# A change to a kernel

A Trainium2 kernel in Tile. Each change is traced through the code before it is run; then its result is given, and at the end why.

## The inputs

From the reference program:

~~~python
D_MODEL = 1024
BATCH = 1
SEQ = 1024
DEPTH = 1
PLE_DIM = 256
POOL_GROUPS = 4
POOL_WIDTH = D_MODEL // 2
POOL_GROUP_DIM = POOL_WIDTH // POOL_GROUPS
POOL_WINDOWS = (2, 4, 8, 16)
MAX_WINDOW = 16
LRU_WIDTH = D_MODEL
LRU_HEADS = 8
LRU_HEAD_DIM = LRU_WIDTH // LRU_HEADS
CONV_WIDTH = 4
LRU_C = 8.0
N_BRANCHES = 2
D_FF = ((8 * D_MODEL // 3 + 255) // 256) * 256
RMS_EPS = 1e-6
IN_COLS = POOL_WIDTH + 2 * LRU_WIDTH + N_BRANCHES * D_MODEL
kernel_name = "hybrid_pool_rglru_gated_block"
_drawn_inputs = setup_inputs
def setup_inputs(seed: int = 0) -> dict:
    key = jax.random.key(seed)
    ks = jax.random.split(key, 32)
    f32 = jnp.float32
    nrm = lambda k, shape, fan_in: jax.random.normal(k, shape, f32) * (fan_in ** -0.5)
    gain = lambda k, shape: 1.0 + 0.02 * jax.random.normal(k, shape, f32)
    small = lambda k, shape: 0.02 * jax.random.normal(k, shape, f32)
    u = jax.random.uniform(ks[14], (DEPTH, LRU_WIDTH), f32, 0.9, 0.999)
    s = u ** (1.0 / LRU_C)
    lru_lambda = jnp.log(s) - jnp.log1p(-s)
    return {
        "x": jax.random.normal(ks[0], (BATCH, SEQ, D_MODEL), f32),
        "p": jax.random.normal(ks[1], (DEPTH, BATCH, SEQ, PLE_DIM), f32),
        "norm1_g": gain(ks[2], (DEPTH, D_MODEL)),
        "w_in": nrm(ks[3], (DEPTH, D_MODEL, IN_COLS), D_MODEL),
        "b_gate": small(ks[4], (DEPTH, N_BRANCHES, D_MODEL)),
        "pool_w": nrm(ks[5], (DEPTH, POOL_GROUPS, POOL_GROUP_DIM, POOL_GROUP_DIM), POOL_GROUP_DIM),
        "pool_scale": 1.0 + 0.1 * jax.random.normal(ks[6], (DEPTH, POOL_WIDTH), f32),
        "pool_proj": nrm(ks[7], (DEPTH, POOL_WIDTH, D_MODEL), POOL_WIDTH),
        "conv_w": nrm(ks[8], (DEPTH, CONV_WIDTH, LRU_WIDTH), CONV_WIDTH),
        "conv_b": small(ks[9], (DEPTH, LRU_WIDTH)),
        "w_rg": nrm(ks[10], (DEPTH, LRU_HEADS, LRU_HEAD_DIM, LRU_HEAD_DIM), LRU_HEAD_DIM),
        "b_rg": small(ks[11], (DEPTH, LRU_HEADS, LRU_HEAD_DIM)),
        "w_ig": nrm(ks[12], (DEPTH, LRU_HEADS, LRU_HEAD_DIM, LRU_HEAD_DIM), LRU_HEAD_DIM),
        "b_ig": small(ks[13], (DEPTH, LRU_HEADS, LRU_HEAD_DIM)),
        "lru_lambda": lru_lambda,
        "lru_proj": nrm(ks[15], (DEPTH, LRU_WIDTH, D_MODEL), LRU_WIDTH),
        "w_out": nrm(ks[16], (DEPTH, D_MODEL, D_MODEL), D_MODEL),
        "norm2_g": gain(ks[17], (DEPTH, D_MODEL)),
        "w_ffn_in": nrm(ks[18], (DEPTH, D_MODEL, 2 * D_FF), D_MODEL),
        "w_ffn_out": nrm(ks[19], (DEPTH, D_FF, D_MODEL), D_FF),
        "ple_norm_g": gain(ks[20], (DEPTH, D_MODEL)),
        "w_ple_gate": nrm(ks[21], (DEPTH, D_MODEL, D_MODEL), D_MODEL),
        "w_ple_proj": nrm(ks[22], (DEPTH, PLE_DIM, D_MODEL), PLE_DIM),
        "final_g": gain(ks[23], (D_MODEL,)),
    }
def setup_inputs(seed=0):
    import zlib
    import numpy as np
    out = dict(_drawn_inputs(seed))
    spreads = {}
    factors = {'norm1_g': 5.045,
     'b_gate': 8.0,
     'b_rg': 8.0,
     'b_ig': 8.0,
     'norm2_g': 4.582,
     'ple_norm_g': 8.0,
     'final_g': 2.904}
    for name, (base, spread) in spreads.items():
        noise = np.random.default_rng([zlib.crc32(name.encode()), seed]).standard_normal(out[name].shape)
        drawn = base * np.exp(spread * noise) if base else spread * noise
        out[name] = __import__('jax').numpy.asarray(drawn.astype(out[name].dtype))
    for name, factor in factors.items():
        out[name] = (out[name] * factor).astype(out[name].dtype)
    return out
~~~

## The kernel

This version passes the check below.

~~~python
from contextlib import ExitStack
import concourse.bass as bass
import concourse.tile as tile
from concourse import mybir
from concourse._compat import with_exitstack
F32 = mybir.dt.float32
F32R = mybir.dt.float32r
AF = mybir.ActivationFunctionType
ALU = mybir.AluOpType
ET = mybir.EngineType
P = 128
D = 1024
T = 1024
H = 512
KD = D // P
DFF = 2816
NJ = DFF // P
PLE = 256
KP = PLE // P
NG = 4
NH = 8
EPS = 1e-6
LRU_C = 8.0
WSLOT = KD * P
FF_BLOCKS = ((0, 6), (6, 12), (12, 17), (17, 22))
C_G1, C_BG, C_PS, C_CW, C_CB, C_BR, C_BI, C_LAM, C_G2, C_G3, C_GF = (
    0, 8, 24, 28, 60, 68, 76, 84, 92, 100, 108)
NCONST = 116
@with_exitstack
def hybrid_block(ctx: ExitStack, tc: tile.TileContext, xT, pT, vec, w_in, w_rgig, w_pool,
                 w_pproj, w_lru, w_out, w_fin, w_fout, w_pg, w_pp, outT):
    nc = tc.nc
    act, dve, pool, pe = nc.scalar, nc.vector, nc.gpsimd, nc.tensor
    cp = ctx.enter_context(tc.tile_pool(name="cp", bufs=1))
    wp = ctx.enter_context(tc.tile_pool(name="wp", bufs=1))
    ap_ = ctx.enter_context(tc.tile_pool(name="ap", bufs=1))
    pp = ctx.enter_context(tc.tile_pool(name="pp", bufs=4, space=bass.MemoryType.PSUM))
    ctx.enter_context(tc.manual_schedule(engines={ET.PE, ET.SP}))
    NA = 42
    def at(name, dt=F32):
        return ap_.tile([P, T], dt, name=name, tag="a", bufs=NA)
    def ps():
        return pp.tile([P, T], F32, name="ps", tag="ps")
    cv = cp.tile([P, NCONST], F32, name="cv")
    nc.sync.dma_start(cv, vec)
    ones = cp.tile([P, P], F32, name="ones")
    pool.memset(ones, 1.0 / D)
    epsc = cp.tile([P, 1], F32, name="epsc")
    pool.memset(epsc, EPS)
    icnt = cp.tile([P, 16], F32, name="icnt")
    for t in range(16):
        pool.memset(icnt[:, t:t + 1], 1.0 / (t + 1))
    def col(base, i):
        return cv[:, base + i:base + i + 1]
    def split_l(dst, x, h):
        dve.tensor_tensor(dst, x, h.bitcast(F32), ALU.subtract)
    def split(x, name):
        h = at(name + "h", F32R)
        lo = at(name + "l", F32R)
        act.copy(h, x)
        split_l(lo, x, h)
        return h, lo
    def split_scaled(x, scale, name):
        h = at(name + "h", F32R)
        lo = at(name + "l", F32R)
        act.activation(h, x, AF.Copy, scale=scale)
        dve.scalar_tensor_tensor(lo, x, scale, h.bitcast(F32), ALU.mult, ALU.subtract)
        return h, lo
    order = []
    ready = {}
    state = {"next": 0}
    def load_next():
        key, src, kk = order[state["next"]]
        state["next"] += 1
        raw = wp.tile([P, WSLOT], F32, name="wr", tag="wr", bufs=2)
        wh = wp.tile([P, WSLOT], F32R, name="wh", tag="wh", bufs=3)
        wl = wp.tile([P, WSLOT], F32R, name="wl", tag="wl", bufs=3)
        n = kk * P
        nc.sync.dma_start(raw[:, :n], src)
        act.copy(wh[:, :n], raw[:, :n])
        split_l(wl[:, :n], raw[:, :n], wh[:, :n])
        ready[key] = (wh, wl)
    def weights(key):
        while key not in ready:
            load_next()
        ahead = 2
        idx = next(i for i, o in enumerate(order) if o[0] == key)
        while state["next"] < len(order) and state["next"] <= idx + ahead:
            load_next()
        return ready.pop(key)
    def mm(out, w, xs, k0=0, wcol=None):
        wh, wl = w
        n = len(xs)
        for k, (xh, xl) in enumerate(xs):
            c = (k0 + k) * P
            a, b = wh[:, c:c + P], wl[:, c:c + P]
            for wt, xt, first, last in ((a, xh, k == 0, False), (a, xl, False, False),
                                        (b, xh, False, k == n - 1)):
                for s in (0, H):
                    pe.matmul(out[:, s:s + H], wt, xt[:, s:s + H], start=first, stop=last)
    def add_square(x, ss, first, name):
        if first:
            act.activation(ss, x, AF.Square)
        else:
            sq = at("sq" + name)
            act.activation(sq, x, AF.Square)
            dve.tensor_add(ss, ss, sq)
    def rstd_of(ss, name):
        m = ps()
        for s in (0, H):
            pe.matmul(m[:, s:s + H], ones, ss[:, s:s + H], start=True, stop=True)
        r = at("r" + name)
        t = at("rt" + name)
        act.activation(t, m, AF.Sqrt, bias=epsc)
        dve.reciprocal(r, t)
        dve.tensor_mul(t, r, r)
        dve.scalar_tensor_tensor(t, m, EPS, t, ALU.add, ALU.mult)
        dve.tensor_scalar(t, t, -0.5, 1.5, ALU.mult, ALU.add)
        dve.tensor_mul(r, r, t)
        return r
    ZP, ZL, ZG, ZS = 0, 4, 12, 20
    order += [(("in", ZL + c), w_in[ZL + c], KD) for c in (0, 1)]
    for c in range(NH):
        order.append((("in", ZG + c), w_in[ZG + c], KD))
        if c + 2 < NH:
            order.append((("in", ZL + c + 2), w_in[ZL + c + 2], KD))
        order.append((("rgig", c), w_rgig[c], 2))
    order += [(("in", ZS + 8), w_in[ZS + 8], KD), (("in", ZS + 9), w_in[ZS + 9], KD)]
    for m in range(KD):
        order.append((("lru", m), w_lru[m], KD))
        if m + 2 < KD:
            order.append((("in", ZS + 8 + m + 2), w_in[ZS + 8 + m + 2], KD))
    order += [(("in", ZP + g), w_in[ZP + g], KD) for g in range(NG)]
    order += [(("in", ZS), w_in[ZS], KD), (("pool", 0), w_pool, NG), (("in", ZS + 1), w_in[ZS + 1], KD)]
    for m in range(KD):
        order.append((("pproj", m), w_pproj[m], NG))
        if m + 2 < KD:
            order.append((("in", ZS + m + 2), w_in[ZS + m + 2], KD))
    order += [(("out", m), w_out[m], KD) for m in range(KD)]
    ff_seq = []
    for b, (j0, j1) in enumerate(FF_BLOCKS):
        for j in range(j0, j1):
            if not (b > 0 and j == j0):
                ff_seq.append(("g", j))
            ff_seq.append(("u", j))
        if b + 1 < len(FF_BLOCKS):
            ff_seq.append(("g", j1))
        ff_seq += [("o", b, m) for m in range(KD)]
    for it in ff_seq:
        if it[0] == "g":
            order.append((it, w_fin[it[1]], KD))
        elif it[0] == "u":
            order.append((it, w_fin[NJ + it[1]], KD))
        else:
            j0, j1 = FF_BLOCKS[it[1]]
            order.append((it, w_fout[it[2], :, j0 * P:j1 * P], j1 - j0))
    for m in range(KD):
        order += [(("pp", m), w_pp[m], KP), (("pg", m), w_pg[m], KD)]
    ss = at("ss1")
    xs = []
    for k in range(KD):
        xk = at("x")
        nc.sync.dma_start(xk, xT[k])
        if k == 0:
            load_next()
            load_next()
        xs.append(split_scaled(xk, col(C_G1, k), "xg"))
        add_square(xk, ss, k == 0, "1")
    lam = cv[:, C_LAM:C_LAM + NH]
    sc = cp.tile([P, 8, NH], F32, name="sc")
    e_, d_, s_, s2, acc, mx, nsp, psp = (sc[:, i, :] for i in range(8))
    act.activation(e_, lam, AF.Abs)
    act.activation(e_, e_, AF.Exp, scale=-1.0)
    dve.tensor_scalar(d_, e_, 2.0, None, ALU.add)
    dve.reciprocal(d_, d_)
    dve.tensor_mul(s_, e_, d_)
    dve.tensor_mul(s2, s_, s_)
    dve.tensor_scalar(acc, s2, 1.0 / 17, 1.0 / 15, ALU.mult, ALU.add)
    for q in (13, 11, 9, 7, 5, 3, 1):
        dve.tensor_mul(acc, acc, s2)
        dve.tensor_scalar(acc, acc, 1.0 / q, None, ALU.add)
    dve.tensor_mul(acc, acc, s_)
    dve.tensor_scalar(mx, lam, -1.0, 0.0, ALU.mult, ALU.max)
    dve.scalar_tensor_tensor(acc, acc, 2.0, mx, ALU.mult, ALU.add)
    dve.tensor_scalar(nsp, acc, -LRU_C, None, ALU.mult)
    dve.tensor_scalar(psp, acc, LRU_C, None, ALU.mult)
    def z_of(key):
        z = ps()
        mm(z, weights(key), xs)
        return z
    zl_ps = {}
    w01 = [weights(("in", ZL + c)) for c in (0, 1)]
    for c in (0, 1):
        zl_ps[c] = ps()
    for k in range(KD):
        xh, xl = xs[k]
        for c in (0, 1):
            wh, wl = w01[c]
            a, b = wh[:, k * P:(k + 1) * P], wl[:, k * P:(k + 1) * P]
            for wt, xt, first, last in ((a, xh, k == 0, False), (a, xl, False, False),
                                        (b, xh, False, k == KD - 1)):
                for s in (0, H):
                    pe.matmul(zl_ps[c][:, s:s + H], wt, xt[:, s:s + H], start=first, stop=last)
    rstd1 = rstd_of(ss, "1")
    def conv(c):
        z = at("zl")
        dve.tensor_mul(z, zl_ps.pop(c), rstd1)
        xc = at("xc")
        dve.tensor_scalar(xc, z, col(C_CW, 3 * NH + c), col(C_CB, c), ALU.mult, ALU.add)
        for j in (2, 1, 0):
            d = 3 - j
            dve.scalar_tensor_tensor(xc[:, d:], z[:, :T - d], col(C_CW, j * NH + c), xc[:, d:],
                                     ALU.mult, ALU.add)
        return xc, split(xc, "xc")
    ys = []
    xcs = {}
    for c in range(NH):
        xcs[c] = conv(c) if c < 2 and c not in xcs else xcs[c]
        zg = z_of(("in", ZG + c))
        gl = at("gl")
        dve.tensor_mul(gl, zg, rstd1)
        act.activation(gl, gl, AF.Gelu_apprx_tanh)
        if c + 2 < NH:
            zl_ps[c + 2] = z_of(("in", ZL + c + 2))
        xc, xcp = xcs.pop(c)
        w = weights(("rgig", c))
        pr, pi = ps(), ps()
        mm(pr, w, [xcp], 0)
        mm(pi, w, [xcp], 1)
        if c + 1 < NH and c + 1 not in xcs:
            xcs[c + 1] = conv(c + 1)
        r = at("r")
        ig = at("ig")
        act.activation(r, pr, AF.Sigmoid, bias=col(C_BR, c))
        act.activation(ig, pi, AF.Sigmoid, bias=col(C_BI, c))
        th = at("th")
        act.activation(th, r, AF.Tanh, scale=psp[:, c:c + 1])
        act.activation(r, r, AF.Exp, scale=nsp[:, c:c + 1])
        q = at("q")
        act.activation(q, r, AF.Square)
        dve.scalar_tensor_tensor(th, q, 1.0, th, ALU.add, ALU.mult)
        dve.tensor_scalar(th, th, 0.0, None, ALU.max)
        act.activation(th, th, AF.Sqrt)
        pool.memset(th[:, 0:1], 1.0)
        dve.tensor_mul(ig, ig, xc)
        dve.tensor_mul(ig, ig, th)
        h = at("h")
        dve.tensor_tensor_scan(h, r, ig, 0.0, ALU.mult, ALU.add)
        dve.tensor_mul(gl, gl, h)
        ys.append(split(gl, "y"))
    def gate(i):
        z = z_of(("in", ZS + i))
        g = at("g")
        dve.tensor_mul(g, z, rstd1)
        act.activation(g, g, AF.Sigmoid, bias=col(C_BG, i))
        return g
    g1 = {m: gate(8 + m) for m in (0, 1)}
    t1 = []
    for m in range(KD):
        y = ps()
        mm(y, weights(("lru", m)), ys)
        g = g1.pop(m)
        dve.tensor_mul(g, g, y)
        t1.append(g)
        if m + 2 < KD:
            g1[m + 2] = gate(8 + m + 2)
    mixed = []
    pooled = []
    for gi in range(NG):
        w = 2 << gi
        zp_ps = z_of(("in", ZP + gi))
        z = at("zp")
        dve.tensor_mul(z, zp_ps, rstd1)
        cur = z
        for i in range(gi + 1):
            d = 1 << i
            nxt = at("ws")
            pool.tensor_copy(nxt[:, :d], cur[:, :d])
            dve.tensor_add(nxt[:, d:], cur[:, d:], cur[:, :T - d])
            cur = nxt
        dve.tensor_mul(cur[:, :w], cur[:, :w], icnt[:, :w])
        dve.tensor_sub(cur[:, :w], cur[:, :w], z[:, :w])
        dve.scalar_tensor_tensor(cur[:, w:], cur[:, w:], 1.0 / w, z[:, w:], ALU.mult, ALU.subtract)
        pooled.append(split(cur, "pl"))
    g0 = {0: gate(0)}
    wpl = weights(("pool", 0))
    g0[1] = gate(1)
    for gi in range(NG):
        mx_ps = ps()
        mm(mx_ps, wpl, [pooled[gi]], gi)
        mixed.append(split_scaled(mx_ps, col(C_PS, gi), "mx"))
    ms = []
    for m in range(KD):
        y = ps()
        mm(y, weights(("pproj", m)), mixed)
        g = g0.pop(m)
        dve.tensor_mul(g, g, y)
        dve.tensor_add(g, g, t1[m])
        ms.append(split(g, "m"))
        if m + 2 < KD:
            g0[m + 2] = gate(m + 2)
    hs, vs = [], []
    ss2 = at("ss2")
    for m in range(KD):
        o = ps()
        w = weights(("out", m))
        xk = at("xr")
        nc.sync.dma_start(xk, xT[m])
        mm(o, w, ms)
        dve.tensor_add(xk, xk, o)
        hs.append(xk)
        vs.append(split_scaled(xk, col(C_G2, m), "v"))
        add_square(xk, ss2, m == 0, "2")
    rstd2 = None
    fs, sg = {}, {}
    ss3 = None
    v2 = []
    for it in ff_seq:
        o = ps()
        if it[0] in "gu":
            mm(o, weights(it), vs)
            if rstd2 is None:
                rstd2 = rstd_of(ss2, "2")
            j = it[1]
            a = at("ff")
            dve.tensor_mul(a, o, rstd2)
            if it[0] == "g":
                act.activation(a, a, AF.Silu)
                sg[j] = a
            else:
                dve.tensor_mul(a, a, sg.pop(j))
                fs[j] = split(a, "f")
        else:
            _, b, m = it
            j0, j1 = FF_BLOCKS[b]
            mm(o, weights(it), [fs[j] for j in range(j0, j1)])
            dve.tensor_add(hs[m], hs[m], o)
            if b == len(FF_BLOCKS) - 1:
                v2.append(split_scaled(hs[m], col(C_G3, m), "v2"))
                if m == 0:
                    ss3 = at("ss3")
                add_square(hs[m], ss3, m == 0, "3")
    pls = []
    for k in range(KP):
        pk = at("pk")
        nc.sync.dma_start(pk, pT[k])
        pls.append(split(pk, "p"))
    ss4 = at("ss4")
    rstd3 = None
    for m in range(KD):
        e = ps()
        mm(e, weights(("pp", m)), pls)
        z = ps()
        mm(z, weights(("pg", m)), v2)
        if rstd3 is None:
            rstd3 = rstd_of(ss3, "3")
        g = at("pg")
        dve.tensor_mul(g, z, rstd3)
        act.activation(g, g, AF.Sigmoid)
        dve.tensor_mul(g, g, e)
        dve.tensor_add(hs[m], hs[m], g)
        add_square(hs[m], ss4, m == 0, "4")
    rstd4 = rstd_of(ss4, "4")
    for m in range(KD):
        dve.scalar_tensor_tensor(hs[m], hs[m], col(C_GF, m), rstd4, ALU.mult, ALU.mult)
        nc.sync.dma_start(outT[m], hs[m])
def kernel(**inputs):
    import numpy as np
    import concourse.bacc as bacc
    from concourse.bass_utils import run_bass_kernel_spmd
    a = {k: np.asarray(v) for k, v in inputs.items()}
    def cols(v):
        return v.reshape(-1, P).T
    def tiles(w):
        k, m = w.shape
        return np.ascontiguousarray(
            w.reshape(k // P, P, m // P, P).transpose(2, 1, 0, 3)).reshape(m // P, P, k)
    vec = np.concatenate([
        cols(a["norm1_g"][0]), cols(a["b_gate"][0].reshape(-1)), cols(a["pool_scale"][0]),
        cols(a["conv_w"][0].reshape(-1)), cols(a["conv_b"][0]), cols(a["b_rg"][0].reshape(-1)),
        cols(a["b_ig"][0].reshape(-1)), cols(a["lru_lambda"][0]), cols(a["norm2_g"][0]),
        cols(a["ple_norm_g"][0]), cols(a["final_g"])], axis=1)
    arrays = {
        "xT": a["x"][0].T.reshape(KD, P, T),
        "pT": a["p"][0, 0].T.reshape(KP, P, T),
        "vec": vec,
        "w_in": tiles(a["w_in"][0]),
        "w_rgig": np.concatenate([a["w_rg"][0], a["w_ig"][0]], axis=2),
        "w_pool": a["pool_w"][0].transpose(1, 0, 2).reshape(P, NG * P),
        "w_pproj": tiles(a["pool_proj"][0]),
        "w_lru": tiles(a["lru_proj"][0]),
        "w_out": tiles(a["w_out"][0]),
        "w_fin": tiles(a["w_ffn_in"][0]),
        "w_fout": tiles(a["w_ffn_out"][0]),
        "w_pg": tiles(a["w_ple_gate"][0]),
        "w_pp": tiles(a["w_ple_proj"][0]),
    }
    arrays = {k: np.ascontiguousarray(v) for k, v in arrays.items()}
    nc = bacc.Bacc("TRN2", target_bir_lowering=False, num_devices=1)
    args = [nc.dram_tensor(k, v.shape, F32, kind="ExternalInput").ap() for k, v in arrays.items()]
    args.append(nc.dram_tensor("outT", (KD, P, T), F32, kind="ExternalOutput").ap())
    with tile.TileContext(nc) as tc:
        hybrid_block(tc, *args)
    r = run_bass_kernel_spmd(nc, [arrays], core_ids=[0])
    got = np.asarray(r.results[0]["outT"])
    return np.ascontiguousarray(got.reshape(D, T).T).reshape(1, T, D)
~~~

## The check

Each version is built for the chip and then run in the instruction-level simulator with its race detector on. The run must end, and the outputs must be finite and agree with the reference within bounds. A version can fail by a data race, a semaphore race, a deadlock, NaN or inf, wrong values, a read of memory that it has not written, or a refusal by the build. The simulator fills memory that was never written with NaN and refuses most reads of bytes that still belong to an earlier tile. Tile gives a tile its slot at its first write; tiles of one tag take their slots in the order in which the code first writes them, while other ready work may be reordered; a deadlock over slots is found when the kernel is built.

## Change 1, to the kernel above

~~~diff
--- before.py
+++ after.py
@@ -22,6 +22,8 @@
 EPS = 1e-6
 LRU_C = 8.0
 WSLOT = KD * P
+NHOLD = 4
+SPLIT = 512
 FF_BLOCKS = ((0, 6), (6, 12), (12, 17), (17, 22))
 C_G1, C_BG, C_PS, C_CW, C_CB, C_BR, C_BI, C_LAM, C_G2, C_G3, C_GF = (
     0, 8, 24, 28, 60, 68, 76, 84, 92, 100, 108)
@@ -35,18 +37,22 @@
     wp = ctx.enter_context(tc.tile_pool(name="wp", bufs=1))
     ap_ = ctx.enter_context(tc.tile_pool(name="ap", bufs=1))
     pp = ctx.enter_context(tc.tile_pool(name="pp", bufs=4, space=bass.MemoryType.PSUM))
-    ctx.enter_context(tc.manual_schedule(engines={ET.PE, ET.SP}))
-    NA = 42
+    ctx.enter_context(tc.manual_schedule(engines={ET.PE, ET.SP, ET.DVE, ET.Activation, ET.Pool}))
+    NA = 43
     def at(name, dt=F32):
         return ap_.tile([P, T], dt, name=name, tag="a", bufs=NA)
     def ps():
         return pp.tile([P, T], F32, name="ps", tag="ps")
     cv = cp.tile([P, NCONST], F32, name="cv")
-    nc.sync.dma_start(cv, vec)
+    act.dma_start(cv, vec)
+    mean = cp.tile([P, 1], F32, name="mean")
+    pool.memset(mean, 1.0 / D)
     ones = cp.tile([P, P], F32, name="ones")
-    pool.memset(ones, 1.0 / D)
-    epsc = cp.tile([P, 1], F32, name="epsc")
-    pool.memset(epsc, EPS)
+    pool.memset(ones, 1.0)
+    ident = cp.tile([P, P], F32, name="ident")
+    pool.memset(ident, 1.0)
+    pool.affine_select(ident, ident, pattern=[[-1, P]], compare_op=ALU.is_equal, fill=0.0, base=0,
+                       channel_multiplier=1)
     icnt = cp.tile([P, 16], F32, name="icnt")
     for t in range(16):
         pool.memset(icnt[:, t:t + 1], 1.0 / (t + 1))
@@ -66,19 +72,26 @@
         act.activation(h, x, AF.Copy, scale=scale)
         dve.scalar_tensor_tensor(lo, x, scale, h.bitcast(F32), ALU.mult, ALU.subtract)
         return h, lo
+    held = {("pg", m) for m in range(KD - NHOLD, KD)}
     order = []
     ready = {}
     state = {"next": 0}
     def load_next():
         key, src, kk = order[state["next"]]
         state["next"] += 1
+        n = kk * P
         raw = wp.tile([P, WSLOT], F32, name="wr", tag="wr", bufs=2)
-        wh = wp.tile([P, WSLOT], F32R, name="wh", tag="wh", bufs=3)
-        wl = wp.tile([P, WSLOT], F32R, name="wl", tag="wl", bufs=3)
-        n = kk * P
-        nc.sync.dma_start(raw[:, :n], src)
-        act.copy(wh[:, :n], raw[:, :n])
-        split_l(wl[:, :n], raw[:, :n], wh[:, :n])
+        if key in held:
+            wh, wl = at("hwh", F32R), at("hwl", F32R)
+        else:
+            wh = wp.tile([P, WSLOT], F32R, name="wh", tag="wh", bufs=3)
+            wl = wp.tile([P, WSLOT], F32R, name="wl", tag="wl", bufs=3)
+        c = n // 2 if state["next"] <= 2 else n
+        for a in range(0, n, c):
+            (act if c < n else nc.sync).dma_start(raw[:, a:a + c], src[:, a:a + c])
+        for a in range(0, n, c):
+            act.copy(wh[:, a:a + c], raw[:, a:a + c])
+            split_l(wl[:, a:a + c], raw[:, a:a + c], wh[:, a:a + c])
         ready[key] = (wh, wl)
     def weights(key):
         while key not in ready:
@@ -88,16 +101,19 @@
         while state["next"] < len(order) and state["next"] <= idx + ahead:
             load_next()
         return ready.pop(key)
-    def mm(out, w, xs, k0=0, wcol=None):
+    def mm(out, w, xs, k0=0, t0=0, t1=T, hook=None):
         wh, wl = w
         n = len(xs)
         for k, (xh, xl) in enumerate(xs):
+            if hook is not None and k == hook[0]:
+                hook[1]()
             c = (k0 + k) * P
             a, b = wh[:, c:c + P], wl[:, c:c + P]
             for wt, xt, first, last in ((a, xh, k == 0, False), (a, xl, False, False),
                                         (b, xh, False, k == n - 1)):
-                for s in (0, H):
-                    pe.matmul(out[:, s:s + H], wt, xt[:, s:s + H], start=first, stop=last)
+                for s in range(t0, t1, H):
+                    e = min(s + H, t1)
+                    pe.matmul(out[:, s - t0:e - t0], wt, xt[:, s:e], start=first, stop=last)
     def add_square(x, ss, first, name):
         if first:
             act.activation(ss, x, AF.Square)
@@ -105,19 +121,37 @@
             sq = at("sq" + name)
             act.activation(sq, x, AF.Square)
             dve.tensor_add(ss, ss, sq)
-    def rstd_of(ss, name):
-        m = ps()
-        for s in (0, H):
-            pe.matmul(m[:, s:s + H], ones, ss[:, s:s + H], start=True, stop=True)
-        r = at("r" + name)
-        t = at("rt" + name)
-        act.activation(t, m, AF.Sqrt, bias=epsc)
-        dve.reciprocal(r, t)
-        dve.tensor_mul(t, r, r)
-        dve.scalar_tensor_tensor(t, m, EPS, t, ALU.add, ALU.mult)
-        dve.tensor_scalar(t, t, -0.5, 1.5, ALU.mult, ALU.add)
-        dve.tensor_mul(r, r, t)
-        return r
+    class Rstd:
+        def __init__(self, ss, t0=0, t1=T):
+            self.ss, self.t0, self.t1, self.n = ss, t0, t1, (t1 - t0) // P
+        def sums(self):
+            n = self.n
+            self.ps = m = ps()
+            for i in range(n):
+                t = self.t0 + i * P
+                pe.matmul(m[:, i:i + 1], self.ss[:, t:t + P], mean, start=True, stop=True)
+            sm = cp.tile([P, 3, 8], F32, name="sm", tag="sm", bufs=2)
+            v, r, t = (sm[:, i, :n] for i in range(3))
+            dve.tensor_scalar(v, m[:, :n], EPS, None, ALU.add)
+            act.activation(t, v, AF.Sqrt)
+            dve.reciprocal(r, t)
+            dve.tensor_mul(t, r, r)
+            dve.tensor_mul(t, t, v)
+            dve.tensor_scalar(t, t, -0.5, 1.5, ALU.mult, ALU.add)
+            dve.tensor_mul(r, r, t)
+            self.diag = at("diag")
+            dve.tensor_tensor(
+                self.diag[:, :n * P].rearrange("p (n x) -> p n x", n=n),
+                ident.rearrange("p (o x) -> p o x", o=1).broadcast_to([P, n, P]),
+                r.rearrange("p (n o) -> p n o", o=1).broadcast_to([P, n, P]), ALU.mult)
+        def spread(self):
+            n = self.n * P
+            rep = at("rstd")
+            for c in range(0, n, H):
+                e = min(c + H, n)
+                pe.matmul(self.ps[:, c:e], ones, self.diag[:, c:e], start=True, stop=True)
+            act.copy(rep[:, self.t0:self.t1], self.ps[:, :n])
+            return rep
     ZP, ZL, ZG, ZS = 0, 4, 12, 20
     order += [(("in", ZL + c), w_in[ZL + c], KD) for c in (0, 1)]
     for c in range(NH):
@@ -155,17 +189,21 @@
             j0, j1 = FF_BLOCKS[it[1]]
             order.append((it, w_fout[it[2], :, j0 * P:j1 * P], j1 - j0))
     for m in range(KD):
-        order += [(("pp", m), w_pp[m], KP), (("pg", m), w_pg[m], KD)]
+        order += [(("pg", m), w_pg[m], KD), (("pp", m), w_pp[m], KP)]
     ss = at("ss1")
     xs = []
+    xks = []
     for k in range(KD):
         xk = at("x")
         nc.sync.dma_start(xk, xT[k])
-        if k == 0:
-            load_next()
-            load_next()
-        xs.append(split_scaled(xk, col(C_G1, k), "xg"))
-        add_square(xk, ss, k == 0, "1")
+        xks.append(xk)
+    load_next()
+    load_next()
+    for k in range(KD):
+        xs.append(split_scaled(xks[k], col(C_G1, k), "xg"))
+        if k > 0:
+            add_square(xks[k - 1], ss, k == 1, "1")
+    add_square(xks[KD - 1], ss, False, "1")
     lam = cv[:, C_LAM:C_LAM + NH]
     sc = cp.tile([P, 8, NH], F32, name="sc")
     e_, d_, s_, s2, acc, mx, nsp, psp = (sc[:, i, :] for i in range(8))
@@ -201,60 +239,110 @@
                                         (b, xh, False, k == KD - 1)):
                 for s in (0, H):
                     pe.matmul(zl_ps[c][:, s:s + H], wt, xt[:, s:s + H], start=first, stop=last)
-    rstd1 = rstd_of(ss, "1")
-    def conv(c):
+    def conv_first(c):
         z = at("zl")
         dve.tensor_mul(z, zl_ps.pop(c), rstd1)
         xc = at("xc")
-        dve.tensor_scalar(xc, z, col(C_CW, 3 * NH + c), col(C_CB, c), ALU.mult, ALU.add)
+        act.activation(xc, z, AF.Identity, scale=col(C_CW, 3 * NH + c), bias=col(C_CB, c))
+        return z, xc
+    def conv_taps(c, z, xc):
         for j in (2, 1, 0):
             d = 3 - j
             dve.scalar_tensor_tensor(xc[:, d:], z[:, :T - d], col(C_CW, j * NH + c), xc[:, d:],
                                      ALU.mult, ALU.add)
-        return xc, split(xc, "xc")
+    def gates(c, pr, pi):
+        r, ig, th, q = at("r"), at("ig"), at("th"), at("q")
+        act.activation(r, pr, AF.Sigmoid, bias=col(C_BR, c))
+        act.activation(ig, pi, AF.Sigmoid, bias=col(C_BI, c))
+        act.activation(th, r, AF.Tanh, scale=psp[:, c:c + 1])
+        act.activation(r, r, AF.Exp, scale=nsp[:, c:c + 1])
+        act.activation(q, r, AF.Square)
+        return r, ig, th, q
     ys = []
+    gls = {}
     xcs = {}
+    chain = None
+    def slot_a(c, product):
+        nonlocal chain
+        nxt = c + 1 if c + 1 < NH else None
+        if nxt is not None:
+            z, xcn = conv_first(nxt)
+        if chain is not None:
+            r, ig, th, q = gates(c - 1, *chain)
+            xc = xcs.pop(c - 1)[0]
+        if nxt is not None:
+            conv_taps(nxt, z, xcn)
+        if chain is not None:
+            dve.tensor_mul(ig, ig, xc)
+            dve.scalar_tensor_tensor(th, q, 1.0, th, ALU.add, ALU.mult)
+            dve.tensor_scalar(th, th, 0.0, None, ALU.max)
+            chain = (r, ig, th)
+        if nxt is not None:
+            xcs[nxt] = (xcn, split(xcn, "xc"))
+        product()
+    def slot_b(c, product, evacuate):
+        nonlocal chain
+        if chain is not None:
+            r, ig, th = chain
+            act.activation(th, th, AF.Sqrt)
+            pool.memset(th[:, 0:1], 1.0)
+            dve.tensor_mul(ig, ig, th)
+            dve.tensor_tensor_scan(ig, r, ig, 0.0, ALU.mult, ALU.add)
+        product()
+        evacuate()
+        if chain is not None:
+            gl = gls.pop(c - 1)
+            dve.tensor_mul(gl, gl, ig)
+            ys.append(split(gl, "y"))
+            chain = None
+    def gelu(c, z):
+        gl = at("gl")
+        dve.tensor_mul(gl, z, rstd1)
+        act.activation(gl, gl, AF.Gelu_apprx_tanh)
+        gls[c] = gl
+    norm1 = Rstd(ss)
+    rstd1 = None
     for c in range(NH):
-        xcs[c] = conv(c) if c < 2 and c not in xcs else xcs[c]
-        zg = z_of(("in", ZG + c))
-        gl = at("gl")
-        dve.tensor_mul(gl, zg, rstd1)
-        act.activation(gl, gl, AF.Gelu_apprx_tanh)
-        if c + 2 < NH:
-            zl_ps[c + 2] = z_of(("in", ZL + c + 2))
-        xc, xcp = xcs.pop(c)
+        hold = {}
+        def product_a(c=c, hold=hold):
+            hold["z"] = z_of(("in", ZG + c))
+        def product_b(c=c):
+            if c + 2 < NH:
+                zl_ps[c + 2] = z_of(("in", ZL + c + 2))
+        if c == 0:
+            z0 = ps()
+            mm(z0, weights(("in", ZG)), xs, hook=(1, norm1.sums))
+            rstd1 = norm1.spread()
+            z, xc0 = conv_first(0)
+            conv_taps(0, z, xc0)
+            xcs[0] = (xc0, split(xc0, "xc"))
+            hold["z"] = z0
+            z, xc1 = conv_first(1)
+            product_b()
+            conv_taps(1, z, xc1)
+            xcs[1] = (xc1, split(xc1, "xc"))
+            gelu(0, z0)
+        else:
+            slot_a(c, product_a)
+            slot_b(c, product_b, lambda: gelu(c, hold["z"]))
         w = weights(("rgig", c))
         pr, pi = ps(), ps()
-        mm(pr, w, [xcp], 0)
-        mm(pi, w, [xcp], 1)
-        if c + 1 < NH and c + 1 not in xcs:
-            xcs[c + 1] = conv(c + 1)
-        r = at("r")
-        ig = at("ig")
-        act.activation(r, pr, AF.Sigmoid, bias=col(C_BR, c))
-        act.activation(ig, pi, AF.Sigmoid, bias=col(C_BI, c))
-        th = at("th")
-        act.activation(th, r, AF.Tanh, scale=psp[:, c:c + 1])
-        act.activation(r, r, AF.Exp, scale=nsp[:, c:c + 1])
-        q = at("q")
-        act.activation(q, r, AF.Square)
-        dve.scalar_tensor_tensor(th, q, 1.0, th, ALU.add, ALU.mult)
-        dve.tensor_scalar(th, th, 0.0, None, ALU.max)
-        act.activation(th, th, AF.Sqrt)
-        pool.memset(th[:, 0:1], 1.0)
-        dve.tensor_mul(ig, ig, xc)
-        dve.tensor_mul(ig, ig, th)
-        h = at("h")
-        dve.tensor_tensor_scan(h, r, ig, 0.0, ALU.mult, ALU.add)
-        dve.tensor_mul(gl, gl, h)
-        ys.append(split(gl, "y"))
+        mm(pr, w, [xcs[c][1]], 0)
+        mm(pi, w, [xcs[c][1]], 1)
+        chain = (pr, pi)
     def gate(i):
         z = z_of(("in", ZS + i))
         g = at("g")
         dve.tensor_mul(g, z, rstd1)
         act.activation(g, g, AF.Sigmoid, bias=col(C_BG, i))
         return g
-    g1 = {m: gate(8 + m) for m in (0, 1)}
+    g1 = {}
+    def gate_of(m):
+        def product():
+            g1[m] = gate(8 + m)
+        return product
+    slot_a(NH, gate_of(0))
+    slot_b(NH, gate_of(1), lambda: None)
     t1 = []
     for m in range(KD):
         y = ps()
@@ -315,12 +403,21 @@
     fs, sg = {}, {}
     ss3 = None
     v2 = []
+    pls = []
     for it in ff_seq:
+        if it == ("o", len(FF_BLOCKS) - 2, 0):
+            for k in range(KP):
+                pk = at("pk")
+                nc.sync.dma_start(pk, pT[k])
+                pls.append(split(pk, "p"))
         o = ps()
         if it[0] in "gu":
-            mm(o, weights(it), vs)
             if rstd2 is None:
-                rstd2 = rstd_of(ss2, "2")
+                norm2 = Rstd(ss2)
+                mm(o, weights(it), vs, hook=(4, norm2.sums))
+                rstd2 = norm2.spread()
+            else:
+                mm(o, weights(it), vs)
             j = it[1]
             a = at("ff")
             dve.tensor_mul(a, o, rstd2)
@@ -340,30 +437,51 @@
                 if m == 0:
                     ss3 = at("ss3")
                 add_square(hs[m], ss3, m == 0, "3")
-    pls = []
-    for k in range(KP):
-        pk = at("pk")
-        nc.sync.dma_start(pk, pT[k])
-        pls.append(split(pk, "p"))
     ss4 = at("ss4")
+    norm3 = Rstd(ss3)
     rstd3 = None
-    for m in range(KD):
+    wple = {}
+    def ple(m, t0, t1, hook=None):
+        nonlocal rstd3
+        n = t1 - t0
+        if m not in wple:
+            wple[m] = weights(("pg", m)), weights(("pp", m))
+        wg, we = wple[m]
+        z = ps()
+        mm(z, wg, v2, 0, t0, t1, hook)
+        if rstd3 is None:
+            rstd3 = norm3.spread()
         e = ps()
-        mm(e, weights(("pp", m)), pls)
-        z = ps()
-        mm(z, weights(("pg", m)), v2)
-        if rstd3 is None:
-            rstd3 = rstd_of(ss3, "3")
-        g = at("pg")
-        dve.tensor_mul(g, z, rstd3)
+        mm(e, we, pls, 0, t0, t1)
+        g = at("pg")[:, :n]
+        hm = hs[m][:, t0:t1]
+        dve.tensor_mul(g, z[:, :n], rstd3[:, t0:t1])
         act.activation(g, g, AF.Sigmoid)
-        dve.tensor_mul(g, g, e)
-        dve.tensor_add(hs[m], hs[m], g)
-        add_square(hs[m], ss4, m == 0, "4")
-    rstd4 = rstd_of(ss4, "4")
-    for m in range(KD):
-        dve.scalar_tensor_tensor(hs[m], hs[m], col(C_GF, m), rstd4, ALU.mult, ALU.mult)
-        nc.sync.dma_start(outT[m], hs[m])
+        dve.tensor_mul(g, g, e[:, :n])
+        dve.tensor_add(hm, hm, g)
+        if m == 0:
+            act.activation(ss4[:, t0:t1], hm, AF.Square)
+        else:
+            sq = at("sq4")[:, :n]
+            act.activation(sq, hm, AF.Square)
+            dve.tensor_add(ss4[:, t0:t1], ss4[:, t0:t1], sq)
+    def finish(norm, t0, t1):
+        rstd4 = norm.spread()
+        for m in range(KD):
+            hm = hs[m][:, t0:t1]
+            dve.scalar_tensor_tensor(hm, hm, col(C_GF, m), rstd4[:, t0:t1], ALU.mult, ALU.mult)
+            nc.sync.dma_start(outT[m, :, t0:t1], hm)
+    for m in range(KD - NHOLD):
+        ple(m, 0, T, (4, norm3.sums) if m == 0 else None)
+    for m in range(KD - NHOLD, KD):
+        ple(m, 0, SPLIT)
+    first, second = Rstd(ss4, 0, SPLIT), Rstd(ss4, SPLIT, T)
+    for m in range(KD - NHOLD, KD):
+        ple(m, SPLIT, T, (5, first.sums) if m == KD - NHOLD else None)
+        if m == KD - NHOLD + 1:
+            finish(first, 0, SPLIT)
+    second.sums()
+    finish(second, SPLIT, T)
 def kernel(**inputs):
     import numpy as np
     import concourse.bacc as bacc
~~~

### Trace

1. Hunks in order.
 - Constants: adds `NHOLD = 4`, `SPLIT = 512`.
 - Setup: all five engines under manual order; `NA` 42 to 43; `cv` loaded from the Activation queue; new `mean`, `ident`; `ones` now 1.0.
 - `load_next`: every key keeps "wr" (2); for `wh` and `wl`, keys in `held` take two slots of tag "a" and others keep "wh" (3), "wl" (3); first two loads are cut in halves.
 - `mm`: column range `t0:t1` and a hook. `Rstd` replaces `rstd_of`: PSUM tag "ps", `sm`, `diag`, `rstd`.
 - `order`: `pg` before `pp`. Inputs: eight `x` tiles loaded first.
 - LRU loop: split into `slot_a`/`slot_b`, in-place scan.
 - FFN: `pls` loaded earlier, `norm2` hooked at k=4.
 - Tail: `ple` in column ranges, `wple` cache, `finish` per half.

2. SBUF total. Tag "a" is 43 × 4096 = 176128 bytes; weights are (2+3+3) × 4096 = 32768; together 208896. Usable space is about 208 KiB (about 212,800), so about 3,900 remain. The constants: cv 464, mean 4, ones 512, ident 512, icnt 64, sc 256, sm 2 × 96 = 192, in all 2004 bytes, about 2048 if each is rounded to 32. It fits.

3. Are the operands in `sums` legal? `pe.matmul(m[:, i:i + 1], self.ss[:, t:t + P], mean, ...)` has a 128-column fp32 stationary operand and a one-column fp32 moving one, giving token sums on partitions, already divided by D. Each has `start=True`; nothing accumulates across them, and the Trainium skill's PSUM page says `first_mm` clears bits, not data, so earlier columns keep their values. `diag` block i holds r for token t0+i*128+p on its diagonal; multiplying by `ones` spreads it to every partition. `rep[:, t0:t1]` is written over exactly the range later read. Values are sound.

4. PSUM slots. A "ps" tile is 4096 bytes, two banks, four tiles fill eight banks. At c=0: zl_ps[0], zl_ps[1], `z0`, then `norm1.ps` is the fourth. The next, in `product_b`, waits for a release: `conv_first(0)` reads `zl_ps.pop(0)` after `spread`, none of which needs the new tile. No cycle there.

5. Tag "a" in the LRU loop. Persistent: xs 16, rstd1 1. At `slot_a(6)`: ys 10, gls[5] 1, xc of 5 1, xcs[6] 3, z and xcn 2, gates 4, new split 2: 40. `slot_b(6)` also reaches 40. At `slot_a(7)`: 17+12+1+1+3+4 = 38. In the lru projection: 16+16+1+8 = 41. All below 43.

6. The in-place scan `dve.tensor_tensor_scan(ig, r, ig, ...)` writes element t after reading element t of the same pattern. `pool.memset(th[:, 0:1], 1.0)` precedes `dve.tensor_mul(ig, ig, th)` in the code, and the tile tracking orders the two engines. `xc` is taken from `xcs.pop(c - 1)` after its split was read by `mm(pr...)`. Nothing is read before it is written.

7. Tag "a" further on. Pool projection at m=5: xs 16, rstd 1, t1 3, mixed 8, ms 10, g 2, split 2 = 42. Output projection at m=7: ms 16, hs 8, vs 16, ss2, sq = 42. FFN before ("o",2,0): hs 8, vs 16, rstd2 1, fs 10, g17 1 = 36, plus pk and splits up to 42. Block 3 at u21: 25+4+8+1+1+2 = 41. These fit.

8. Tag "a" in the tail: hs 8, v2 16, pls 4, rstd3, ss4 = 30; held pg4..pg7 add 8 = 38; diag, g, sq make 41. That suffices as well. So the held `pg` weights have room; which other weights does the split pass keep?

9. `held = {("pg", m) for m in range(KD - NHOLD, KD)}` names only `pg`. In `ple`, `wple[m] = weights(("pg", m)), weights(("pp", m))` caches both, and `mm(e, we, pls, 0, t0, t1)` reads `pp` in both passes. The first pass is `ple(m, 0, SPLIT)` for m = 4, 5, 6, 7; the second is `ple(m, SPLIT, T, ...)` for the same m. So pp4 must survive from its load until `ple(4, 512, 1024)`, and likewise pp5, pp6, pp7.

10. Their storage: `("pp", m)` is not in `held`, so `load_next` takes the else branch, `name="wh", tag="wh", bufs=3` and the same for "wl". A `pp` uses only n = 256 columns but occupies a whole slot.

11. By hand, with held `pg` taking no "wh" slot: pp3 was last read in `ple(3)`. The "wh" sequence is then pp4, pp5, pp6, pp7, with bufs 3. pp1 and pp4 share a slot, as do pp2-era and pp3-era tiles in rotation (pg3 lies among them too); all of those have their last reads in `ple(0..3)`, so pp4, pp5 and pp6 get slots. At that point all three are occupied by tiles that still have a second-pass reader. pp7 is first written by `act.copy(wh[:, a:a + c], ...)` and needs one of them.

12. Who frees a slot? The earliest release is pp4's, after the PE matmuls of `ple(4, 512, 1024)`. PE is in manual order: `ple(7, 0, 512)` is issued before `ple(4, 512, 1024)`, and its `mm(e, we, ...)` reads pp7. Thus pp7's copy waits for pp4's last read, which lies behind a PE matmul waiting on pp7. The Activation queue is also in code order, so everything after that copy stops with it, including the sigmoids of pass one.

13. Could lookahead change it? `weights(("pp", 5))` loads up to two entries further, pg6 and pp6; `weights(("pg", 6))` adds pg7 at most, and `weights(("pp", 6))` reaches pp7. This only moves the waiting copy earlier; the four overlapping lifetimes against three slots remain. Step 11's exact slot pairing is loose, but the count of four live tiles does not depend on it.

14. Can the first halves' dependency be broken by a re-load? `if m not in wple` prevents any second fetch, and `ready.pop(key)` happened once. No.

15. Remaining places. `finish(first, 0, SPLIT)` reads `hs[m][:, 0:512]` after all eight first halves are updated, and `ss4[:, 0:512]` is complete by then. `ident` via `affine_select` keeps p - x = 0 and fills 0.0 elsewhere. The transposed `order` matches the call order in `ple`. The early DMA halves `src[:, a:a + c]` cover 0:512 and 512:1024. No other fault appears.

16. Weighing. The arithmetic, space and tag "a" are sound. The one fault is certain on every schedule: tags "wh" and "wl" need four live `pp` tiles with three slots, and the only releasing matmuls follow the waiting one on PE. Since deadlock over slots is found at build, the forecast is that the build reports a deadlock before any value is computed.

Verdict before the run: it deadlocks (chance of passing: 3 in 100).

### Result

The version deadlocked.

~~~text
DeadlockException: Deadlock detected!
Tile wh_8584 (needed by I-8587, InstTensorCopy from kernel.py::93) is waiting for a slot of tag 'wh' (without tag= or offset=, a tile's tag is its name) of pool 'wp' (bufs=3); all of that tag's slots are held by wh_8398, wh_8480, wh_8532.
If the tiles on a line above must be live at the same time, raise bufs= for their tag or give some of them another tag.
  line 520, in kernel: with tile.TileContext(nc) as tc:
~~~

## Trying a fix

Steps 11 and 12 found this: `wh_8584` is the `wh` of pp7, and likely `wh_8398`, `wh_8480`, `wh_8532` are pp4, pp5, pp6. Four held slots lack space, so a repair must end each lifetime within a pass; loading `pp` again does.

~~~diff
--- before.py
+++ after.py
@@ -191,4 +191,5 @@
     for m in range(KD):
         order += [(("pg", m), w_pg[m], KD), (("pp", m), w_pp[m], KP)]
+    order += [(("pq", m), w_pp[m], KP) for m in range(KD - NHOLD, KD)]
     ss = at("ss1")
     xs = []
@@ -446,6 +447,6 @@
         n = t1 - t0
         if m not in wple:
-            wple[m] = weights(("pg", m)), weights(("pp", m))
-        wg, we = wple[m]
+            wple[m] = weights(("pg", m))
+        wg, we = wple[m], weights(("pp" if t0 == 0 else "pq", m))
         z = ps()
         mm(z, wg, v2, 0, t0, t1, hook)
~~~

Each `pp` tile now has its last read within its own pass. With three slots, pq4 to pq7 reuse those of pp5, pp6, pp7 and pq4, whose reads are already issued before each copy. No SBUF is added, and tag "a" peaks at 41 of 43 in the tail. The remaining risk is a second fault hidden behind the build's refusal, in the tail or in the values, which were never run. Chance of passing: 86 in 100.

The patched version passed the check.

The pass confirms that ending `pp`'s lifetimes within a pass breaks the cycle; the patched version was not run on a chip. The patch cures the fault but gives up keeping `pp`: four are loaded and split twice. "peaks at 41 of 43" is false: by last readers the tail peaks at 39. So "Four held slots lack space" and "must end each lifetime" are false too: the four spare slots of tag "a" could hold four 256-column `pp`.

## Why change 1 failed

The rule is slot count against overlapping lifetimes under a fixed engine order; it comes from the code and the message. Before the change, each `pp` was read in a single `mm(e, weights(("pp", m)), pls)` over the whole width, so its slot was free again within the same iteration, and no `wple` kept a tile for a later pass.

On a chip. The build stops while the instructions are being ordered, so no program exists and nothing reaches a chip.

The trace in hindsight. The forecast was right. Steps 9 to 12 decided it: uncovered `pp` keys, four lifetimes against three slots, and the PE order.

False details:
- Step 5, "`slot_b(6)` also reaches 40": by last readers it is 37 (xs 16, rstd1, ys 10, two gl, two xc triples 6, the new split 2; `ig` is read for the last time before that split). The 40 of `slot_a(6)` is 38, since z, q and the xc of 5 are dead before the new split.
- Step 7, "splits up to 42": 36 + first pair 2 + pk 1 + second pair 2 = 41. Its other sums also keep tiles past their last reader: the pool projection at m=5 peaks at 41 (t1[5] is dead before the split), the output projection at 39 (ms is dead before the last vs and sq), and block 3 at 38 (vs is dead before the last split).
- Step 8, "diag, g, sq make 41": g is read for the last time before sq is written, and pg4 is dead before the g that follows diag, so the peak is 39.
- Step 11, "pp1 and pp4 share a slot": in rotation from pg0, pp4 follows pp2, pp5 follows pg3, pp6 follows pp3.
- Step 12, "including the sigmoids of pass one": only those of m = 6 and 7 come after the pp7 copy.

The result settles that the lookahead does not break the cycle.

To carry over. When a loop is split into two passes that reuse cached tiles, check every tile kept between the passes, small ones too, and count the lifetimes that overlap against the `bufs` of their tag: too many deadlock where the read that would free a slot is ordered behind the write that waits for it.
